# A change to a kernel

A Trainium2 kernel in raw Bass. Each change is traced through the code before it is run; then its result is given, and at the end why.

## The inputs

From the reference program:

~~~python
D_MODEL = 1024
BATCH = 1
SEQ = 256
DEPTH = 2
D_FF = 2816
MLA_HEADS = 4
MLA_Q_LORA = 384
MLA_KV_LORA = 256
MLA_NOPE = 128
MLA_ROPE = 64
MLA_V = 128
MLA_W = MLA_HEADS * MLA_V
MLSTM_HEADS = 4
MLSTM_DH = 128
MLSTM_W = MLSTM_HEADS * MLSTM_DH
MLSTM_CONV = 4
RET_HEADS = 4
RET_DH = 128
RET_W = RET_HEADS * RET_DH
N_BRANCH = 3
Q_BLOCK = 128
CHUNK = 128
ROPE_THETA = 10000.0
NORM_EPS = 1e-5
NEG_INF = -1e30
DN_ALPHA = (2 * DEPTH) ** 0.25
DN_BETA = (8 * DEPTH) ** -0.25
IN_SPLITS = (MLA_Q_LORA, MLA_KV_LORA, MLA_ROPE,
             MLSTM_W, MLSTM_W, MLSTM_W,
             MLSTM_HEADS, MLSTM_HEADS, MLSTM_W,
             RET_W, RET_W, RET_W, RET_W,
             N_BRANCH * D_MODEL)
IN_COLS = sum(IN_SPLITS)
kernel_name = 'hybrid_mla_mlstm_retention_macaron_deepnorm'
~~~

The reference program's inputs, by name, type and shape:

~~~text
x: float32 [1, 256, 1024]
positions: int32 [1, 256]
ffn1_w_gate: float32 [2, 1024, 2816]
ffn1_w_up: float32 [2, 1024, 2816]
ffn1_w_down: float32 [2, 2816, 1024]
ln1_g: float32 [2, 1024]
ln1_b: float32 [2, 1024]
w_in: float32 [2, 1024, 7880]
mla_q_norm_g: float32 [2, 384]
mla_w_uq: float32 [2, 384, 768]
mla_kv_norm_g: float32 [2, 256]
mla_w_ukv: float32 [2, 256, 1024]
mlstm_conv_w: float32 [2, 4, 1024]
mlstm_conv_b: float32 [2, 1024]
mlstm_gate_b: float32 [2, 8]
mlstm_norm_g: float32 [2, 512]
ret_norm_g: float32 [2, 512]
w_br_mla: float32 [2, 512, 1024]
w_br_mlstm: float32 [2, 512, 1024]
w_br_ret: float32 [2, 512, 1024]
gate_b: float32 [2, 3, 1024]
w_out: float32 [2, 1024, 1024]
ln2_g: float32 [2, 1024]
ln2_b: float32 [2, 1024]
ffn2_w_gate: float32 [2, 1024, 2816]
ffn2_w_up: float32 [2, 1024, 2816]
ffn2_w_down: float32 [2, 2816, 1024]
ln3_g: float32 [2, 1024]
ln3_b: float32 [2, 1024]
~~~

## The kernel

This version passes the check below. Parts that the changes do not touch are left out, as marked.

~~~python
from contextlib import ExitStack
import concourse.bass as bass
import numpy as np
from concourse import mybir
F32 = mybir.dt.float32
F32R = mybir.dt.float32r
I32 = mybir.dt.int32
ALU = mybir.AluOpType
ACT = mybir.ActivationFunctionType
AX = mybir.AxisListType
P = 128
DEPTH, SEQ, D_MODEL, D_FF = 2, 256, 1024, 2816
TT = SEQ // P
KC = D_MODEL // P
HEADS, DH = 4, 128
ROPE = 64
# ... lines 17 to 21 left out
MLA_SCALE = (DH + ROPE) ** -0.5
# ... lines 23 to 47 left out
CONST_SIZES = dict(ident=P, ones=P, mask=384, pmask=384, decay=HEADS * 384, sel=HEADS * P,
# ... lines 49 to 60 left out
def constants():
# ... lines 62 to 65 left out
    c[:, at["ones"]:at["ones"] + P] = 1.0
# ... lines 67 to 79 left out
    for n, half in enumerate((DH // 2, ROPE // 2)):
# ... lines 81 to 86 left out
def build(nc, a):
# ... lines 88 to 104 left out
    cos_r, sin_r, cos_m, sin_m = (tables[:, n, :] for n in range(4))
# ... lines 106 to 111 left out
    xf = sb("xf", [P, KC, SEQ])
    r_rows, r_y, r_b, r_qk, r_rq, r_rk = (region(n) for n in (3072, 24576, 15360, 8192, 4096, 4096))
    r_u2, r_mv = region(22656), region(4 * TT * HEADS * (DH + 1))
    stats = sb("stats", [P, TT, 2, 6])
    mv = sb("mv", [P, TT, 2])
    std = sb("std", [P, TT])
    rstd = sb("rstd", [P, TT])
    shift = sb("shift", [P, TT])
# ... lines 120 to 122 left out
    a_col = sb("a_col", [P, 2, TT, HEADS])
# ... lines 124 to 129 left out
    z = place("z", [P, TT, D_MODEL], F32, r_u2)
# ... lines 131 to 136 left out
    rv = place("rv", [P, TT, HEADS * DH], F32, r_u2)
    rg = place("rg", [P, HEADS, TT, DH], F32, r_u2 + 4096)
    rot = place("rot", [P, 2 * SEQ], F32, r_u2 + 8320)
# ... lines 140 to 151 left out
    hq = place("hq", [P, 2, 2, TT], F32, r_rows + 576)
# ... lines 153 to 164 left out
    q_nope = place("q_nope", [P, HEADS, SEQ], F32, r_b + 1024)
    k_nope = place("k_nope", [P, HEADS, SEQ], F32, r_b + 7168)
    v_mla = place("v_mla", [P, TT, HEADS * DH], F32, r_b + 11264)
    hn = place("hn", [P, 4, 2 * SEQ], F32, r_b)
    mo = place("mo", [P, HEADS, TT, DH], F32, r_b + 8192)
# ... lines 170 to 172 left out
    ml_v = place("ml_v", [P, TT, HEADS, DH + 1], F32, r_mv)
# ... lines 174 to 181 left out
    ps = ctx.enter_context(nc.psum_tensor("ps", [P, 8, 512], F32))
# ... lines 183 to 188 left out
    ident, ones = C("ident"), C("ones")
    square_loaded, const_loaded = sem("square_loaded"), sem("const_loaded")
    x_loaded, out_stored = [sem(f"x_loaded{t}") for t in range(TT)], sem("out_stored")
    w_loaded = [sem(f"w_loaded{s}") for s in range(RING)]
    c2_loaded = sem("c2_loaded")
    w_hi, w_lo, w_used = sem("w_hi"), sem("w_lo"), sem("w_used")
# ... lines 195 to 212 left out
    lat_std, lat_rstd, lat_scaled = sem("lat_std"), sem("lat_rstd"), sem("lat_scaled")
    lat_hi, lat_lo = sem("lat_hi"), sem("lat_lo")
    rot_copied, rot_parts, rotated = sem("rot_copied"), sem("rot_parts"), sem("rotated")
    conv_pad, conv_copied, conv_tap, qk_silu = sem("conv_pad"), sem("conv_copied"), sem("conv_tap"), sem("qk_silu")
    q_copied, k_copied, v_copied = sem("q_copied"), sem("k_copied"), sem("v_copied")
# ... lines 218 to 234 left out
    def done_no(n):
        return n + 1
# ... lines 237 to 246 left out
    def unit(ring, n, lo=0, size=None):
        if ring is whi:
# ... lines 249 to 259 left out
    for n in range(1, N_UNITS):
        assert n % RING == 0 or shift_of(n - 1) <= shift_of(n)
    def nth_ffn(l, w):
        return 2 * l + w
    def step_no(l, w, j):
        return nth_ffn(l, w) * NF + j + 1
    def gate_no(l, w, j):
        return nth_ffn(l, w) * (NF - 1) + j
    def up_no(l, w, j):
        return nth_ffn(l, w) * (NF - 2) + j
    def tile_no(stage, t):
        return stage * TT + t + 1
    def half_no(stage, t, half):
        return (stage * TT + t) * 2 + half + 1
    MIX_SIZE = ([2048] * 4 + [KC * C2] + [2048] * 4 + [QC * 384] * 2 + [VC * 1024]
                + [2048] * (MIX_FIXED - 12 + MIX_LOOP + MIX_OUT))
    def size_of(n):
        k = n % U_LAYER - MIX_BASE
        return MIX_SIZE[k] if 0 <= k < U_MIX else UNIT
    def flat(ap):
        return ap.rearrange("p a b -> p (a b)")
    def halves(ap):
        return ap.rearrange("p (a b) -> p a b", a=2)
    def twice(table):
        return table.unsqueeze(1).broadcast_to([P, 2, SEQ])
    PROJ = ["c0", "c1", "c2", "qk0", "qk1", "qk2", "qk3", "qn0", "qr", "qn1", "kn0", "kn1", "v0", "v1",
# ... lines 286 to 291 stand in the diff
    GATE_BANK, BRANCH_BANK = (4, 5), (6, 7)
    FFN_GATE, FFN_UP, TILE_BANK = 6, 4, (6, 4)
    block = ctx.enter_context(nc.Block())
    @block.sync
    def _(sp):
        for s, n in ((gates_ready, 1), (branch_added, 1)):
            sp.sem_inc(s, n)
        def load_x(t):
            sp.dma_start(z[:, t, :], a["x"][0, t * P:(t + 1) * P, :]).then_inc(x_loaded[t], 16)
        load_x(0)
        def load(n, src, shape):
            if n >= RING:
                sp.wait_ge(w_used, done_no(freed_by(n)))
            sp.dma_start(unit(raw, n).rearrange("p (a b) -> p a b", a=shape[0]), src)\
              .then_inc(w_loaded[n % RING], 16)
        def chunks(src):
            return src.rearrange("(k p) n -> p k n", p=P)
        def load_in(l, m, lo, n):
            load(l * U_LAYER + MIX_BASE + m, chunks(a["w_in"][l, :, lo:lo + n]), (KC, n))
        def load_half(l, m, lo, half):
            rows = slice(half * D_MODEL // 2, (half + 1) * D_MODEL // 2)
            load(l * U_LAYER + MIX_BASE + m, chunks(a["w_in"][l, rows, lo:lo + 512]), (KC // 2, 512))
        def ffn(l, w):
            base = l * U_LAYER + FFN_BASE[w]
            wg, wu, wd = (a[f"ffn{w + 1}_w_{n}"] for n in ("gate", "up", "down"))
            def cols(src, f):
# ... lines 318 to 320 left out
            if l == w == 0:
                for n, src in enumerate((cols(wg, 0), cols(wu, 0))):
                    dst = unit(raw, n).rearrange("p (a b) -> p a b", a=KC)
                    sp.dma_start(dst[:, 0:KC // 2, :], src[:, 0:KC // 2, :]).then_inc(half_loaded[n], 16)
                    sp.dma_start(dst[:, KC // 2:, :], src[:, KC // 2:, :]).then_inc(w_loaded[n], 16)
# ... lines 326 to 335 left out
        def mixer(l):
# ... lines 337 to 343 left out
            dst = unit(raw, n).rearrange("p (a b) -> p a b", a=KC)
            for c0, lo, width in ((0, 512, 192), (192, C_GATES, 32), (C2 - HEADS, C_GATES + HEADS, HEADS)):
                sp.dma_start(dst[:, :, c0:c0 + width], chunks(a["w_in"][l, :, lo:lo + width]))\
# ... lines 347 to 370 left out
        for i, dst in enumerate((g_row, b_row)):
            sp.dma_start(dst[:, :], a["ln_rows"][DEPTH - 1, 2, i, :].partition_broadcast(P)).then_inc(rows_loaded, 16)
        for half in range(2 * TT):
# ... lines 374 to 376 left out
        sp.wait_ge(out_stored, 2 * TT * 16)
    @block.gpsimd
    def _(pool):
# ... lines 380 to 386 left out
        for n in range(4):
# ... lines 388 to 390 left out
            pool.tensor_scalar(ang[:, :], pos_f[:, :], C("invf", 1, n // 2), None, ALU.mult).then_inc(angle_step, 1)
            pool.wait_ge(angle_step, s0 + 1)
            pool.tensor_scalar(turns[:, :], ang[:, :], 1 / TWO_PI, quarter, ALU.mult, ALU.add).then_inc(angle_step, 1)
# ... lines 394 to 397 left out
            for i, part in enumerate((PI_A, PI_B, PI_C)):
                pool.wait_ge(angle_step, s0 + 4 + 2 * i)
                pool.tensor_scalar(whole[:, :], turns[:, :], part, None, ALU.mult).then_inc(angle_step, 1)
# ... lines 401 to 407 left out
        for n in (1, 3):
            pool.tensor_scalar(tables[:, n, :], tables[:, n, :], C("sign", 1, n // 2), None,
                               ALU.mult).then_inc(sign_ready, 1)
    @block.scalar
    def _(act):
        def hi(n):
            if n % U_LAYER == MIX_BASE + 4:
                act.wait_ge(c2_loaded, (n // U_LAYER + 1) * 48)
            else:
                act.wait_ge(w_loaded[n % RING], load_no(n) * 16)
            act.activation(unit(whi, n), unit(raw, n), ACT.Copy).then_inc(w_hi, 1)
        def ffn(l, w):
# ... lines 420 to 427 left out
            def gate_of(j):
# ... lines 429 to 431 left out
                act.activation(halves(gsum[:, :]), ps[:, FFN_GATE:FFN_GATE + 2, SEQ:], ACT.Copy).then_inc(gate_part, 1)
# ... lines 433 to 439 left out
            def up_of(j):
                act.wait_ge(w_used, done_no(base + 3 * j))
                act.activation(halves(usum[:, :]), ps[:, FFN_UP:FFN_UP + 2, SEQ:], ACT.Copy).then_inc(up_part, 1)
            if nth:
                hi(base + 2)
            tile_silu(0)
            hi(base + 3)
            tile_silu(1)
            hi(base + 4)
            for j in range(1, NF):
                hi(base + 3 * j + 2)
                gate_of(j)
                silu_of(j)
                if base + 3 * j + 3 < N_UNITS:
                    hi(base + 3 * j + 3)
                if j < NF - 1:
                    up_of(j)
                if base + 3 * j + 4 < N_UNITS:
                    hi(base + 3 * j + 4)
        def scale_x(stage, t):
            act.wait_ge(rows_turned, half_no(stage, t, 1))
            tok = slice(t * P, (t + 1) * P)
            for k in range(4, KC):
                src = ps[:, 5, (k - 4) * P:(k - 3) * P]
                if stage == 0:
                    last = act.activation(xf[:, k, tok], src, ACT.Copy)
                else:
                    l, w = (stage - 1) // 3, (stage - 1) % 3
                    last = act.activation(xf[:, k, tok], src, ACT.Identity, bias=par_col(l, "ln_b", 8 * w + k),
                                          scale=par_col(l, "ln_g", 8 * w + k))
            last.then_inc(x_upper, 1)
        def layer_norm(l, w):
            turn = l * 3 + w
            act.activation(warm[:, :], C("eps", 1), ACT.Sqrt)
            for t in range(TT):
                act.wait_ge(ln_var, tile_no(turn, t))
                act.activation(std[:, t:t + 1], mv[:, t, 1:2], ACT.Sqrt,
                               bias=C("eps", 1, 1)).then_inc(ln_std, 1)
                if turn == 3 * DEPTH - 1:
                    continue
                act.wait_ge(ln_shift, tile_no(turn, t))
                act.activation(z[:, t, 512:], ps[:, 2 * t + 1, :], ACT.Identity, bias=shift[:, t:t + 1],
                               scale=rstd[:, t:t + 1]).then_inc(rows_up, 1)
                scale_x(turn + 1, t)
        def mixer(l):
            m0 = l * U_LAYER + MIX_BASE
# ... lines 486 to 492 stand in the diff
                return last
            def exps(h):
                act.wait_ge(s_negmax, l * 4 + (h + 1))
                for q, (c0, c1) in enumerate(((0, P), (P, 3 * P))):
                    last = act.activation(sc[:, h % 2, c0:c1], sc[:, h % 2, c0:c1], ACT.Exp,
                                          bias=mx[:, h, q:q + 1], accum_out=rowsum[:, h, q:q + 1])
                last.then_inc(s_exp, 1)
            def pt_copy(h):
                act.wait_ge(p_turned, l * 4 + (h + 1))
                copy(pt[:, h % 2, :], f"T{h}", 0, 384).then_inc(p_copied, 1)
            def bc_copy(p):
                act.wait_ge(bc_done, l * 2 + (p + 1))
                copy(flat(bc[:, 2 * p:2 * p + 2, :]), f"bc{p}").then_inc(bc_copied, 1)
            def decay(h):
                act.wait_ge(decay_arg, l * 4 + (h + 1))
                act.activation(sc[:, h % 2, :], sc[:, h % 2, :], ACT.Exp, scale=-1.0).then_inc(decay_ready, 1)
            def gates(dst, t, job, func):
                return act.activation(dst[:, :, t, :], ps[:, BANK[job], :].rearrange("p (h d) -> p h d", h=HEADS), func)
            def head_std(g):
                act.wait_ge(h_var, l * 4 + (2 * g + 2))
                act.activation(hsd[:, 2 * g:2 * g + 2, :], hmv[:, 2 * g:2 * g + 2, :, 1], ACT.Sqrt,
                               bias=C("eps", 1)).then_inc(h_std, 1)
            hi(m0 + 2)
            hi(m0 + 3)
            if l == 0:
                act.wait_ge(sign_ready, 2)
                act.activation(tables[:, :, :], tables[:, :, :], ACT.Sin).then_inc(sin_ready, 1)
            hi(m0 + 4)
            hi(m0 + 5)
            act.wait_ge(w_used, done_no(m0 + 2))
            copy(flat(lat[:, 0:2, :]), "c0").then_inc(lat_copied, 1)
            hi(m0 + 6)
            act.wait_ge(w_used, done_no(m0 + 3))
            copy(flat(lat[:, 2:4, :]), "c1").then_inc(lat_copied, 1)
            hi(m0 + 7)
            act.wait_ge(w_used, done_no(m0 + 4))
            copy(lat[:, 4, :], "c2", 0, SEQ).then_inc(lat_copied, 1)
            for p0 in (0, ROPE):
                copy(rot[p0:p0 + ROPE, 0:SEQ], "c2", SEQ, SEQ, src=slice(0, ROPE))
            for i in range(4):
                p0, p1 = 32 * i, 32 * (1 - i % 2)
                last = copy(rot_sw[p0:p0 + 32, 0:SEQ], "c2", SEQ, SEQ, src=slice(p1, p1 + 32))
            last.then_inc(rot_copied, 1)
            act.activation(row_i[:, :], ps[ROPE:ROPE + HEADS, BANK["c2"], SEQ:], ACT.Identity,
                           bias=par_col(l, "i_b", 0)[ROPE:ROPE + HEADS, :])
            act.activation(row_f[:, :], ps[96:96 + HEADS, BANK["c2"], SEQ:], ACT.Identity,
                           bias=par_col(l, "f_b", 0)[96:96 + HEADS, :]).then_inc(f_pre, 1)
            hi(m0 + 8)
            act.wait_ge(lat_summed, l + 1)
            act.activation(lat_rs[:, 0:SEQ], ps[:, BANK["rms"], 0:SEQ], ACT.Sqrt, scale=1.0 / Q_LORA, bias=C("eps", 1))
            act.activation(lat_rs[:, SEQ:], ps[:, BANK["rms"], SEQ:], ACT.Sqrt, scale=1.0 / KV_LORA,
                           bias=C("eps", 1)).then_inc(lat_std, 1)
            for i in range(4):
                act.wait_ge(w_used, done_no(m0 + 5 + i))
                act.activation(conv_in[:, 2 * i:2 * i + 2, CONV - 1:PADW], halves(ps[:, BANK[f"qk{i}"], :]),
                               ACT.Copy).then_inc(conv_copied, 1)
                hi(m0 + 9 + i)
# ... lines 550 to 562 stand in the diff
            exps(0)
            exps(1)
            hi(m0 + 15)
            act.wait_ge(f_abs, l + 1)
            act.activation(row_t[:, :], row_t[:, :], ACT.Exp, scale=-1.0).then_inc(f_exp, 1)
            act.wait_ge(f_exp, l + 1)
            act.activation(row_t[:, :], row_t[:, :], ACT.Ln, bias=C("one")[0:HEADS, :]).then_inc(f_log, 1)
            pt_copy(0)
            pt_copy(1)
            act.wait_ge(conv_tap, l * 32 + 32)
            act.activation(ml_qk[:, 4:8, :], ml_qk[:, 4:8, :], ACT.Silu).then_inc(qk_silu, 1)
            hi(m0 + 16)
            act.wait_ge(gm_row_ready, l + 1)
            act.activation(row_m[:, SEQ:], row_t[:, :], ACT.Exp, scale=-1.0).then_inc(floor_ready, 1)
            act.wait_ge(w_used, done_no(m0 + 12))
            act.wait_ge(rotated, l * 6 + 2)
            swap("rq0", 64).then_inc(rot_copied, 1)
            exps(2)
            exps(3)
            hi(m0 + 17)
            act.wait_ge(w_used, done_no(m0 + 13))
            act.wait_ge(rotated, l * 6 + 3)
            swap("rq1", 64).then_inc(rot_copied, 1)
            act.wait_ge(mla_done, l * 2 + 1)
            pt_copy(2)
            pt_copy(3)
            hi(m0 + 18)
            bc_copy(0)
            act.wait_ge(w_used, done_no(m0 + 14))
            act.wait_ge(rotated, l * 6 + 4)
            swap("rk0", 64).then_inc(rot_copied, 1)
            decay(0)
            decay(1)
            hi(m0 + 19)
            act.wait_ge(w_used, done_no(m0 + 15))
            act.wait_ge(rotated, l * 6 + 5)
            swap("rk1", 64).then_inc(rot_copied, 1)
            hi(m0 + 20)
            bc_copy(1)
            hi(m0 + 21)
            decay(2)
            decay(3)
            hi(m0 + 22)
            hi(m0 + 23)
            act.wait_ge(w_used, done_no(m0 + 19))
            for t in range(TT):
                gates(mo, t, f"mo{t}", ACT.Sigmoid).then_inc(mo_ready, 1)
            head_std(0)
            hi(m0 + 24)
            hi(m0 + 25)
            act.wait_ge(w_used, done_no(m0 + 21))
            for t in range(TT):
                gates(rg, t, f"rg{t}", ACT.Silu).then_inc(rg_ready, 1)
            head_std(1)
            for b in range(3):
                turn = l * 3 + b
                for h in range(2):
                    for i in range(3):
                        hi(m0 + 26 + 6 * b + 3 * h + i)
# ... lines 622 to 631 left out
            hi(m0 + 44)
            hi(m0 + 45)
# ... lines 634 to 644 left out
        hi(2)
# ... lines 646 to 655 left out
    def _(dve):
# ... lines 657 to 659 left out
        def ffn(l, w):
            base = l * U_LAYER + FFN_BASE[w]
            nth = nth_ffn(l, w)
            def tile_product(t):
# ... lines 664 to 669 left out
                dve.scalar_tensor_tensor(out=hid[:, part], in0=ps[:, TILE_BANK[t] + 1, 0:SEQ], scalar=0.5 / ALPHA,
                                         in1=silu[:, part], op0=ALU.mult, op1=ALU.mult).then_inc(tok_hid, 1)
# ... lines 672 to 676 left out
            def gate_sum(j):
                dve.wait_ge(gate_part, gate_no(l, w, j))
                dve.tensor_tensor(halves(gsum[:, :]), ps[:, FFN_GATE:FFN_GATE + 2, 0:SEQ], halves(gsum[:, :]), ALU.add)\
                   .then_inc(gate_summed, 1)
            def product(j):
                if j < NF - 1:
                    dve.wait_ge(up_part, up_no(l, w, j))
                    dve.tensor_tensor(halves(usum[:, :]), ps[:, FFN_UP:FFN_UP + 2, 0:SEQ], halves(usum[:, :]), ALU.add)\
# ... lines 685 to 692 left out
                dve.scalar_tensor_tensor(out=hid[:, :], in0=up, scalar=0.5 / ALPHA, in1=silu[:, :],
                                         op0=ALU.mult, op1=ALU.mult).then_inc(prod_done, 1)
# ... lines 695 to 720 left out
        def split_x(stage, t, half):
            part, tok = slice(4 * half, 4 * half + 4), slice(t * P, (t + 1) * P)
            dve.tensor_copy(xhi[:, part, tok], xf[:, part, tok]).then_inc(x_hi, 1)
            dve.wait_ge(x_hi, half_no(stage, t, half))
            dve.tensor_tensor(xlo[:, part, tok], xf[:, part, tok], xhi[:, part, tok].bitcast(F32),
                              ALU.subtract).then_inc(x_ready, 1)
        def scale_x(stage, t):
            dve.wait_ge(rows_turned, half_no(stage, t, 0))
            tok = slice(t * P, (t + 1) * P)
            if stage == 0:
                last = dve.tensor_copy(xf[:, 0:4, tok], ps[:, 4, :].rearrange("p (k n) -> p k n", k=4))
            else:
                l, w = (stage - 1) // 3, (stage - 1) % 3
                for k in range(4):
                    last = dve.tensor_scalar(xf[:, k, tok], ps[:, 4, k * P:(k + 1) * P], par_col(l, "ln_g", 8 * w + k),
                                             par_col(l, "ln_b", 8 * w + k), ALU.mult, ALU.add)
# ... lines 737 to 739 left out
        def layer_norm(l, w):
# ... lines 741 to 748 left out
            def aggregate(t):
                dve.wait_ge(ln_stats, turn * 4 + (2 * t + 2))
                dve.bn_aggr(mv[:, t, :], flat(stats[:, t, :, :])).then_inc(ln_var, 1)
# ... lines 752 to 755 left out
            def store_rows(t):
                dve.wait_ge(rows_loaded, 32)
                dve.wait_ge(ln_var, tile_no(turn, t))
                for c in range(2):
# ... lines 760 to 762 left out
                    dve.scalar_tensor_tensor(out=z[:, t, part], in0=ps[:, 2 * t + c, :], scalar=mv[:, t, 0:1],
                                             in1=g_row[:, part], op0=ALU.subtract, op1=ALU.mult).then_inc(rows_scaled, 1)
                for c in range(2):
                    part = slice(512 * c, 512 * c + 512)
                    dve.wait_ge(rows_scaled, 2 * t + c + 1)
                    dve.scalar_tensor_tensor(out=z[:, t, part], in0=z[:, t, part], scalar=rstd[:, t:t + 1],
                                             in1=b_row[:, part], op0=ALU.mult, op1=ALU.add).then_inc(out_ready, 1)
            def normalise(t):
                dve.scalar_tensor_tensor(out=shift[:, t:t + 1], in0=mv[:, t, 0:1], scalar=-1.0, in1=rstd[:, t:t + 1],
                                         op0=ALU.mult, op1=ALU.mult).then_inc(ln_shift, 1)
                dve.tensor_scalar(z[:, t, 0:512], ps[:, 2 * t, :], mv[:, t, 0:1], rstd[:, t:t + 1],
                                  ALU.subtract, ALU.mult).then_inc(rows_lo, 1)
# ... lines 775 to 777 left out
            if last_turn:
                store_rows(0)
                measure(2)
                measure(3)
                aggregate(1)
                store_rows(1)
                return
            invert(0)
            normalise(0)
            scale_x(turn + 1, 0)
            measure(2)
            dve.wait_ge(x_upper, tile_no(turn + 1, 0))
            split_x(turn + 1, 0, 1)
            measure(3)
            aggregate(1)
            invert(1)
            normalise(1)
            scale_x(turn + 1, 1)
            dve.wait_ge(x_upper, tile_no(turn + 1, 1))
            split_x(turn + 1, 1, 1)
        def mixer(l):
            m0 = l * U_LAYER + MIX_BASE
            def stt(out, in0, scalar, op0, in1, op1):
                return dve.scalar_tensor_tensor(out=out, in0=in0, scalar=scalar, in1=in1, op0=op0, op1=op1)
            def rotate(r, dst, cos, sin, n=2):
                def wide(x):
# ... lines 804 to 811 stand in the diff
                    for i in range(2):
                        r_h = slice(ROPE * i, ROPE * i + ROPE)
                        last = dve.tensor_tensor(q_rope[r_h, i::2, :], wide(rot)[r_h], wide(rot_sw)[r_h], ALU.add)
                    last.then_inc(rotated, 1)
                else:
                    dve.tensor_tensor(dst, wide(rot), wide(rot_sw), ALU.add).then_inc(rotated, 1)
            def conv(i):
                dve.wait_ge(conv_copied, l * 4 + (i + 1))
                dve.wait_ge(conv_pad, l + 1)
                for n, tap in enumerate(range(CONV - 1, -1, -1)):
                    for c, j in enumerate((2 * i, 2 * i + 1)):
                        col = par_col(l, "conv_w", 8 * tap + j)
                        shifted = conv_in[:, j, tap:tap + SEQ]
                        if n == 0:
                            dve.tensor_scalar(ml_qk[:, j, :], shifted, col, par_col(l, "conv_b", j),
                                              ALU.mult, ALU.add).then_inc(conv_tap, 1)
                        else:
                            dve.wait_ge(conv_tap, l * 32 + (8 * i + 2 * (n - 1) + c + 1))
                            stt(ml_qk[:, j, :], shifted, col, ALU.mult, ml_qk[:, j, :], ALU.add).then_inc(conv_tap, 1)
            def scores(h):
                dve.wait_ge(s_done, l * 4 + (h + 1))
                if h >= 2:
                    dve.wait_ge(p_turned, l * 4 + (h - 1))
                stt(sc[:, h % 2, :], ps[:, BANK[f"S{h}"], 0:384], MLA_SCALE, ALU.mult, C("mask"),
                    ALU.add).then_inc(s_masked, 1)
                dve.wait_ge(s_masked, l * 4 + (h + 1))
# ... lines 838 to 841 left out
                dve.tensor_scalar(mx[:, h, :], mx[:, h, :], -1.0, None, ALU.mult).then_inc(s_negmax, 1)
            def probs(h):
# ... lines 844 to 846 left out
                for q, (c0, c1) in enumerate(((0, P), (P, 3 * P))):
                    last = dve.tensor_scalar(sc[:, h % 2, c0:c1], sc[:, h % 2, c0:c1], rinv[:, h, q:q + 1],
                                             None, ALU.mult)
                last.then_inc(s_probs, 1)
            def split_y(n, src):
                hi_p, lo_p = (flat(t[:, n // 2, 2 * (n % 2):2 * (n % 2) + 2, :]) for t in (yhi, ylo))
# ... lines 853 to 869 left out
            def weigh(h):
                dve.wait_ge(ml_scored, l * 4 + (h + 1))
                dve.wait_ge(decay_ready, l * 4 + (h + 1))
                stt(sc[:, h % 2, :], ps[:, BANK[f"mS{h}"], 0:384], HEAD_SCALE, ALU.mult, sc[:, h % 2, :],
                    ALU.mult).then_inc(ml_probs, 1)
            def ml_scale(n):
                for i in range(2):
                    den = ps[:, BANK[f"mpv{2 * n + i}"], DH::SEQ]
                    dve.wait_ge(ml_summed, l * 4 + (2 * n + i + 1))
                    stt(hq[:, n, i, :], den, -1.0, ALU.mult, a_col[:, 1, :, 2 * n + i], ALU.max).then_inc(den_step, 1)
# ... lines 880 to 886 left out
                for i in range(2):
                    num = halves(ps[:, BANK[f"mpv{2 * n + i}"], :])[:, :, 0:DH]
                    dve.tensor_tensor(halves(hn[:, n, i * SEQ:(i + 1) * SEQ]), num,
                                      hq[:, n, i, :].unsqueeze(2).broadcast_to([P, TT, DH]), ALU.mult)\
# ... lines 891 to 907 left out
            def head_norm(n):
                dve.wait_ge(h_rstd, l * 2 + (n // 2 + 1))
                for k in range(4):
                    last = dve.tensor_scalar(hn[:, n, k * DH:(k + 1) * DH], head_rows(n, k), hmv[:, n, k, 0:1],
                                             hsd[:, n, k:k + 1], ALU.subtract, ALU.mult)
# ... lines 913 to 916 left out
                dve.tensor_tensor(hn[:, n, :], hn[:, n, :], gates, ALU.mult).then_inc(h_ready, 1)
            def gain_out(n):
                dve.wait_ge(h_turned, l * 4 + (n + 1))
                for i in range(2):
                    hd = 2 * (n % 2) + i
                    src, g = ps[:, BANK[f"hT{n}"], i * SEQ:(i + 1) * SEQ], par_col(l, "ml_g" if n < 2 else "rt_g", hd)
                    last = dve.tensor_scalar(yhi[:, 1 + n // 2, hd, :], src, g, None, ALU.mult)
                last.then_inc(y_hi, 1)
                dve.wait_ge(y_hi, l * 6 + (n + 3))
                for i in range(2):
                    hd = 2 * (n % 2) + i
                    src, g = ps[:, BANK[f"hT{n}"], i * SEQ:(i + 1) * SEQ], par_col(l, "ml_g" if n < 2 else "rt_g", hd)
                    last = stt(ylo[:, 1 + n // 2, hd, :], src, g, ALU.mult, yhi[:, 1 + n // 2, hd, :].bitcast(F32),
                               ALU.subtract)
                last.then_inc(y_lo, 1)
            def ret_probs(h):
# ... lines 933 to 935 left out
                stt(pt[:, h % 2, :], ps[:, BANK[f"rS{h}"], 0:384], HEAD_SCALE, ALU.mult,
                    C("decay", 384, 384 * h), ALU.mult).then_inc(rt_probs, 1)
            dve.memset(conv_in[:, :, 0:CONV - 1], 0.0).then_inc(conv_pad, 1)
            for i in range(2):
                dve.memset(q_rope[ROPE * i:ROPE * i + ROPE, 1 - i::2, :], 0.0)
# ... lines 941 to 945 left out
            for t in range(TT):
                dve.tensor_copy(ml_v[:, t, :, 0:DH], ps[:, BANK[f"mv{t}"], :].rearrange("p (h d) -> p h d", h=HEADS))\
                   .then_inc(v_copied, 1)
            lo(m0 + 5)
            for i in range(3):
                part = slice(2 * i, min(2 * i + 2, QC + VC))
                dve.wait_ge(lat_copied, l * 3 + (i + 1))
                dve.tensor_tensor(lat_sq[:, part, :], lat[:, part, :], lat[:, part, :],
                                  ALU.mult).then_inc(lat_squared, 1)
                dve.wait_ge(lat_squared, l * 3 + (i + 1))
                c, more = ((0, 1), (0, 2), (3, 4))[i]
                dve.tensor_tensor(lat_sq[:, c, :], lat_sq[:, c, :], lat_sq[:, more, :], ALU.add).then_inc(lat_added, 1)
                if i < 2:
                    lo(m0 + 6 + i)
            rotate(0, k_rope[:, :], cos_m, sin_m, 1)
            lo(m0 + 8)
            dve.wait_ge(lat_std, l + 1)
            dve.reciprocal(lat_rs[:, :], lat_rs[:, :]).then_inc(lat_rstd, 1)
            dve.wait_ge(lat_rstd, l + 1)
            for c in range(QC + VC):
                g = par_col(l, "q_g", c) if c < QC else par_col(l, "kv_g", c - QC)
                last = stt(lat[:, c, :], lat[:, c, :], g, ALU.mult,
                           lat_rs[:, 0:SEQ] if c < QC else lat_rs[:, SEQ:], ALU.mult)
            last.then_inc(lat_scaled, 1)
            dve.wait_ge(lat_scaled, l + 1)
            dve.tensor_copy(lhi[:, :, :], lat[:, :, :]).then_inc(lat_hi, 1)
            dve.wait_ge(lat_hi, l + 1)
            dve.tensor_tensor(llo[:, :, :], lat[:, :, :], lhi[:, :, :].bitcast(F32), ALU.subtract).then_inc(lat_lo, 1)
            conv(0)
            lo(m0 + 9)
            conv(1)
# ... lines 977 to 984 stand in the diff
                dve.tensor_copy(v_mla[:, t, :], ps[:, BANK[f"v{t}"], :]).then_inc(v_copied, 1)
            scores(0)
            scores(1)
            dve.wait_ge(f_pre, l + 1)
            stt(row_t[:, :], row_f[:, :], -1.0, ALU.mult, row_f[:, :], ALU.max).then_inc(f_abs, 1)
            probs(0)
            probs(1)
            lo(m0 + 14)
            conv(3)
            lo(m0 + 15)
            dve.wait_ge(f_log, l + 1)
            dve.memset(row_m[:, SEQ:], 0.0)
            stt(row_f[:, :], row_f[:, :], 0.0, ALU.min, row_t[:, :], ALU.subtract).then_inc(log_f, 1)
            dve.wait_ge(log_f, l + 1)
            dve.tensor_tensor_scan(row_t[:, :], row_f[:, :], row_m[:, SEQ:], 0.0, ALU.add,
                                   ALU.add).then_inc(g_row_ready, 1)
            dve.wait_ge(g_row_ready, l + 1)
            dve.tensor_tensor(row_i[:, :], row_i[:, :], row_t[:, :], ALU.subtract).then_inc(a_row_ready, 1)
            dve.wait_ge(a_row_ready, l + 1)
            dve.tensor_tensor_scan(row_m[:, 0:SEQ], row_i[:, :], row_i[:, :], 0.0, ALU.max,
                                   ALU.max).then_inc(m_row_ready, 1)
            dve.wait_ge(m_row_ready, l + 1)
            dve.tensor_tensor(row_t[:, :], row_t[:, :], row_m[:, 0:SEQ], ALU.add).then_inc(gm_row_ready, 1)
            y_mla(0)
            scores(2)
# ... lines 1010 to 1012 left out
            rotate(2, rq[:, 0:2, :], cos_r, sin_r)
# ... lines 1014 to 1016 left out
            dve.tensor_copy(a_col[:, :, :, :].rearrange("p c t h -> p (c t h)"),
                            ps[:, BANK["aT"], 0:2 * TT * HEADS]).then_inc(a_copied, 1)
            rotate(3, rq[:, 2:4, :], cos_r, sin_r)
# ... lines 1020 to 1025 left out
            rotate(4, rk[:, 0:2, :], cos_r, sin_r)
            lo(m0 + 19)
            ml_scale(0)
            rotate(5, rk[:, 2:4, :], cos_r, sin_r)
# ... lines 1030 to 1036 left out
            for t in range(TT):
                dve.tensor_copy(rv[:, t, :], ps[:, BANK[f"rv{t}"], :]).then_inc(v_copied, 1)
# ... lines 1039 to 1054 left out
            for b in range(3):
                turn = l * 3 + b
                for h in range(2):
# ... lines 1058 to 1068 left out
                    for c in range(2):
                        part = gate[:, 2 * c:2 * c + 2, :]
                        dst = merged[:, 4 * h + 2 * c:4 * h + 2 * c + 2, :]
                        if b == 0:
                            stt(dst, halves(ps[:, BRANCH_BANK[c], :]), 1.0 / ALPHA, ALU.mult, part, ALU.mult)\
                                .then_inc(branch_added, 1)
                        else:
                            stt(part, halves(ps[:, BRANCH_BANK[c], :]), 1.0 / ALPHA, ALU.mult, part, ALU.mult)\
                                .then_inc(gate_used, 1)
                    for c in range(2):
                        if b:
                            dst = merged[:, 4 * h + 2 * c:4 * h + 2 * c + 2, :]
                            dve.wait_ge(gate_used, l * 8 + (4 * b + 2 * h + c - 3))
                            dve.wait_ge(branch_added, turn * 4 + (2 * h + c - 2))
                            dve.tensor_tensor(dst, dst, gate[:, 2 * c:2 * c + 2, :], ALU.add).then_inc(branch_added, 1)
# ... lines 1084 to 1123 left out
    def _(pe):
# ... lines 1125 to 1149 left out
        def seed(t, half):
            for k in range(4 * half, 4 * half + 4):
                pe.matmul(ps[:, 2 * t + half, (k % 4) * P:(k % 4 + 1) * P], xf[:, k, t * P:(t + 1) * P],
# ... lines 1153 to 1162 left out
        def two_chunks(bank, n, width=256, n_k=KC, xh=x_h, xl=x_l):
# ... lines 1164 to 1222 left out
        def ffn(l, w):
# ... lines 1224 to 1250 left out
            def tile_up(t):
                out, halves_k = ps[:, TILE_BANK[t] + 1, 0:SEQ], (range(0, KC // 2), range(KC // 2, KC))
                wh, wl = slot(base + 1, FB)
                for x in (xhi, xlo):
                    for half, kks in enumerate(halves_k):
# ... lines 1256 to 1259 left out
                        tile_pass(out, wh, x, t, kks, 0, start=x is xhi and half == 0)
# ... lines 1261 to 1275 left out
            for j in range(1, NF):
# ... lines 1277 to 1284 left out
                if j == 1:
                    pe.wait_ge(tok_hid, tile_no(nth, 1))
                    for c in range(2):
                        for t in range(TT):
# ... lines 1289 to 1313 left out
        def mixer(l):
            m0 = l * U_LAYER + MIX_BASE
            stage = l * 3 + 1
            def project(m, job):
                pe.wait_ge(w_lo, done_no(m0 + m))
                two_chunks(BANK[job], m0 + m).then_inc(w_used, 1)
            def values_half(m, jobs, half):
                pe.wait_ge(w_lo, done_no(m0 + m))
                for t, job in enumerate(jobs):
                    for kk in range(KC // 2):
                        last = tile_columns(ps[:, BANK[job], :], m0 + m, kk, half * KC // 2 + kk, t,
# ... lines 1325 to 1328 left out
            def mla_scores(h):
                out = ps[:, BANK[f"S{h}"], :]
                for q, (lo_c, hi_c, n) in enumerate(((0, P, P), (P, 3 * P, SEQ))):
                    tok = slice(q * P, (q + 1) * P)
                    pe.matmul(out[:, lo_c:hi_c], q_nope[:, h, tok], k_nope[:, h, 0:n], start=True, stop=False)
# ... lines 1334 to 1354 left out
            def ret_values(p):
                for i in range(2):
                    pe.wait_ge(rt_probs, l * 4 + (2 * p + i + 1))
                    outs = [ps[:, BANK[f"rpv{p}"], (2 * i + t) * DH:(2 * i + t + 1) * DH] for t in range(TT)]
                    cols = slice((2 * p + i) * DH, (2 * p + i + 1) * DH)
                    last = token_values(outs, pt[:, i, :], [rv[:, t, cols] for t in range(TT)])
                last.then_inc(rt_summed, 1)
            def key_scores(job, q, k, h):
                out = ps[:, BANK[job], :]
# ... lines 1364 to 1369 left out
            def ml_values(h):
                outs = [ps[:, BANK[f"mpv{h}"], t * SEQ:t * SEQ + DH + 1] for t in range(TT)]
                pe.wait_ge(ml_probs, l * 4 + (h + 1))
                token_values(outs, sc[:, h % 2, :], [ml_v[:, t, h, :] for t in range(TT)]).then_inc(ml_summed, 1)
            def spread(p):
                pe.wait_ge(zeros_ready, 1)
                for i in range(2):
                    last = pe.matmul(ps[:, BANK[f"bc{p}"], i * SEQ:(i + 1) * SEQ], C("sel", P, (2 * p + i) * P),
                                     rows_all[:, 0:SEQ], start=True, stop=True)
                last.then_inc(bc_done, 1)
            def head_turn(n):
                pe.wait_ge(h_ready, l * 4 + (n + 1))
                for k in range(4):
                    last = pe.transpose(ps[:, BANK[f"hT{n}"], k * P:(k + 1) * P], hn[:, n, k * DH:(k + 1) * DH], ident)
                last.then_inc(h_turned, 1)
            def first_values(t, half):
                out, kks, first = ps[:, BANK[f"mv{t}"], :], range(4 * half, 4 * half + 4), 4 * half
                wh, wl = slot(m0 + half, 512)
                pe.wait_ge(w_lo, done_no(m0 + half))
                pe.wait_ge(x_hi, half_no(stage, t, half))
                tile_pass(out, wh, xhi, t, kks, first, start=half == 0)
                if t == 0 and half == 1:
                    turn_rows(stage, 1)
                pe.wait_ge(x_ready, half_no(stage, t, half))
                tile_pass(out, wh, xlo, t, kks, first)
                return tile_pass(out, wl, xhi, t, kks, first, stop=half == 1)
            first_values(0, 0)
# ... lines 1397 to 1402 stand in the diff
            pe.wait_ge(v_copied, l * 6 + 1)
            features(ps[:, BANK["c2"], 0:SEQ], m0 + 4, C2, slice(0, P), x_h, x_l, KC)
            last = features(ps[0:C2 - P, BANK["c2"], SEQ:], m0 + 4, C2, slice(P, C2), x_h, x_l, KC)
            last.then_inc(w_used, 1)
            pe.wait_ge(v_copied, l * 6 + 2)
            project(5, "qk0")
            pe.wait_ge(lat_added, l * 3 + 3)
            pe.matmul(ps[:, BANK["rms"], 0:SEQ], ones, lat_sq[:, 0, :], start=True, stop=True)
            pe.matmul(ps[:, BANK["rms"], SEQ:], ones, lat_sq[:, QC, :], start=True, stop=True).then_inc(lat_summed, 1)
            pe.wait_ge(lat_copied, l * 3 + 1)
            project(6, "qk1")
            pe.wait_ge(lat_copied, l * 3 + 2)
            project(7, "qk2")
            pe.wait_ge(f_pre, l + 1)
            project(8, "qk3")
            pe.wait_ge(lat_lo, l + 1)
            q_h, q_l = latent(0)
            for i in range(2):
                k = m0 + 9 + i
                pe.wait_ge(w_lo, done_no(k))
                if i == 0:
                    pe.wait_ge(conv_copied, l * 4 + 2)
                else:
                    pe.wait_ge(conv_copied, l * 4 + 3)
                two_chunks(BANK[f"qn{i}"], k, 384, QC, q_h, q_l)
                features(ps[:, BANK["qr"], i * SEQ:(i + 1) * SEQ], k, 384, slice(2 * P, 3 * P), q_h, q_l, QC)\
                    .then_inc(w_used, 1)
            k = m0 + 11
            k_h, k_l = latent(QC)
            pe.wait_ge(w_lo, done_no(k))
            for i in range(2):
                if i == 0:
                    pe.wait_ge(conv_copied, l * 4 + 4)
                else:
                    pe.wait_ge(q_copied, l * 2 + 1)
                for c in range(2):
                    last = features(ps[:, BANK[f"kn{i}"], c * SEQ:(c + 1) * SEQ], k, 1024,
# ... lines 1440 to 1450 stand in the diff
                                 wv[0][:, kk, :, P:256], wv[1][:, kk, :, P:256], kk == 0, kk == VC - 1)
            last.then_inc(w_used, 1)
            pe.wait_ge(rotated, l * 6 + 2)
            pe.wait_ge(k_copied, l * 2 + 1)
# ... lines 1455 to 1462 stand in the diff
            pe.wait_ge(s_masked, l * 4 + 1)
            mla_values(0)
            pe.wait_ge(s_masked, l * 4 + 2)
# ... lines 1466 to 1472 stand in the diff
            pe.wait_ge(p_copied, l * 4 + 2)
            pe.wait_ge(floor_ready, l + 1)
            for c, rows in enumerate((row_i, row_m[:, SEQ:])):
                for t in range(TT):
                    pos = (c * TT + t) * HEADS
                    last = pe.matmul(ps[:, BANK["aT"], pos:pos + HEADS], rows[:, t * P:(t + 1) * P],
                                     ident[0:HEADS, 0:HEADS], start=True, stop=True)
            last.then_inc(a_turned, 1)
            pe.wait_ge(s_masked, l * 4 + 3)
# ... lines 1482 to 1488 stand in the diff
            mla_values(1)
            pe.wait_ge(qk_silu, l * 2 + 2)
            pe.wait_ge(p_copied, l * 4 + 4)
            ml_scores(0)
            ml_scores(1)
            pe.wait_ge(rot_copied, l * 6 + 4)
            values_half(16, ("rv0", "rv1"), 0)
            pe.wait_ge(ones_set, l + 1)
            pe.wait_ge(bc_copied, l * 2 + 1)
            ml_values(0)
            pe.wait_ge(y_lo, l * 6 + 2)
            ml_values(1)
            spread(1)
            values_half(17, ("rv0", "rv1"), 1)
            ml_scores(2)
            pe.wait_ge(bc_copied, l * 2 + 2)
            ml_scores(3)
            pe.wait_ge(rot_copied, l * 6 + 6)
            values_half(18, ("mo0", "mo1"), 0)
            pe.wait_ge(h_scaled, l * 4 + 1)
            ml_values(2)
            pe.wait_ge(h_scaled, l * 4 + 2)
            ml_values(3)
            pe.wait_ge(rotated, l * 6 + 6)
            ret_scores(0)
            ret_scores(1)
            values_half(19, ("mo0", "mo1"), 1)
            pe.wait_ge(h_scaled, l * 4 + 3)
            pe.wait_ge(v_copied, l * 6 + 6)
            ret_values(0)
            ret_scores(2)
            ret_scores(3)
            values_half(20, ("rg0", "rg1"), 0)
            pe.wait_ge(h_scaled, l * 4 + 4)
            ret_values(1)
            values_half(21, ("rg0", "rg1"), 1)
            for b in range(3):
                turn = l * 3 + b
                for h in range(2):
                    for i in range(2):
                        k = m0 + 22 + 6 * b + 3 * h + i
                        pe.wait_ge(w_lo, done_no(k))
# ... lines 1531 to 1536 stand in the diff
                            head_turn(2 * h + 1)
                    k = m0 + 24 + 6 * b + 3 * h
                    pe.wait_ge(w_lo, done_no(k))
                    if h and b:
                        pe.wait_ge(gate_used, l * 8 + (4 * b - 2))
                    elif h:
                        pe.wait_ge(branch_added, turn * 4 + 3)
                        pe.matmul(ps[:, BRANCH_BANK[0], 0:SEQ], ones, xf[:, 0, :], start=True, stop=True)
                    else:
                        pe.wait_ge(branch_added, turn * 4 + 1)
                        pe.wait_ge(rg_ready, l * 2 + 2)
                        pe.wait_ge(y_lo, l * 6 + (2 * b + 2))
                    for c in range(4):
                        last = features(ps[:, BRANCH_BANK[c // 2], (c % 2) * SEQ:(c % 2 + 1) * SEQ], k, 512,
                                        slice(c * P, (c + 1) * P), lambda kk: yhi[:, b, kk, :],
                                        lambda kk: ylo[:, b, kk, :], HEADS)
                    last.then_inc(w_used, 1)
            def merged_chunks(i):
                def pick(kk, t):
                    return mhi[:, 2 * i + kk, t * P:(t + 1) * P], mlo[:, 2 * i + kk, t * P:(t + 1) * P]
                return pick
            for i in range(MIX_OUT):
                k = m0 + 40 + i
                pe.wait_ge(w_lo, done_no(k))
                pe.wait_ge(m_lo, l * 4 + (i + 1))
                if i == 0:
                    for t in range(TT):
# ... lines 1564 to 1579 left out
def lay_out(inputs):
# ... lines 1581 to 1584 left out
    uq = np.asarray(inputs["mla_w_uq"]).reshape(DEPTH, Q_LORA, 2, 2, DH + ROPE)
    a["mla_w_uq"] = np.concatenate([uq[..., :DH].reshape(DEPTH, Q_LORA, 2, 2 * DH),
                                    uq[..., DH:].reshape(DEPTH, Q_LORA, 2, 2 * ROPE)], axis=3)\
# ... lines 1588 to 1597 left out
    parts = dict(
# ... lines 1599 to 1605 left out
        i_b=rows_as_column(gate_b[:, :HEADS], ROPE), f_b=rows_as_column(gate_b[:, HEADS:], 96))
# ... lines 1607 to 1621 left out
~~~

## The check

Each version is built for the chip and then run in the instruction-level simulator with its race detector on. The run must end, and the outputs must be finite and agree with the reference within bounds. A version can fail by a data race, a semaphore race, a deadlock, NaN or inf, wrong values, a read of memory that it has not written, or a refusal by the build. The simulator fills memory that was never written with NaN and refuses most reads of bytes that still belong to an earlier tile. The race detector takes semaphore waits and drains, with what follows from them, as order. Queue order serves between TensorE's matmuls and transposes, except in the row-tile case below; on another engine it does not order a compute instruction's write after an earlier compute instruction's read, whatever the distance. It also counts as data races, when nothing orders them, two engines on one PSUM bank and 32-partition quadrant, reads included; two matmuls from different row tiles of one tiling mode into one bank and quadrant; and two Pool instructions in which different Q7 cores both read or both write the same 16 partitions, the cores being counted from each operand's start partition. A wait on an engine's compute instruction covers its earlier compute instructions. Most reads of SBUF or PSUM bytes last written under another tensor's name are refused, padding included.

## Change 1, to the kernel above

~~~diff
--- before.py
+++ after.py
@@ -286,6 +286,7 @@
             "rq0", "rq1", "rk0", "rk1", "rv0", "rv1", "mo0", "mo1", "rg0", "rg1"]
     SMALL = ["rms", "S0", "S1", "T0", "T1", "pv0", "S2", "S3", "pv1", "T2", "T3", "bc0"]
     BANK = {n: 4 + i % 4 for i, n in enumerate(PROJ)} | {n: i % 4 for i, n in enumerate(SMALL)}
+    BANK |= {"v0": 3, "v1": 0}
     BANK |= {"mv0": 6, "mv1": 7, "aT": 0, "mS0": 1, "mS1": 2, "mpv0": 3, "mpv1": 0, "bc1": 1, "mS2": 2, "mS3": 1,
              "mpv2": 3, "mpv3": 0, "rS0": 2, "rS1": 1, "rpv0": 3, "rS2": 2, "rS3": 1, "rpv1": 0,
              "hT0": 2, "hT1": 1, "hT2": 3, "hT3": 0}
@@ -486,7 +487,8 @@
             def copy(dst, job, lo=0, n=512, func=ACT.Copy, src=slice(0, P)):
                 return act.activation(dst, ps[src, BANK[job], lo:lo + n], func)
             def swap(job, half):
-                copy(rot[:, :], job)
+                if half == ROPE:
+                    copy(rot[:, :], job)
                 for p0 in range(0, P, half):
                     p1 = p0 ^ half
                     last = copy(rot_sw[p0:p0 + half, :], job, src=slice(p1, p1 + half))
@@ -550,13 +552,13 @@
             act.wait_ge(w_used, done_no(m0 + 9))
             copy(flat(q_nope[:, 0:2, :]), "qn0").then_inc(q_copied, 1)
             act.wait_ge(w_used, done_no(m0 + 10))
-            copy(flat(q_nope[:, 2:4, :]), "qn1").then_inc(q_copied, 1)
             act.wait_ge(rotated, l * 6 + 1)
             swap("qr", 32).then_inc(rot_copied, 1)
-            hi(m0 + 13)
+            copy(flat(q_nope[:, 2:4, :]), "qn1").then_inc(q_copied, 1)
             act.wait_ge(k_done, l + 1)
             copy(flat(k_nope[:, 0:2, :]), "kn0").then_inc(k_copied, 1)
             copy(flat(k_nope[:, 2:4, :]), "kn1").then_inc(k_copied, 1)
+            hi(m0 + 13)
             hi(m0 + 14)
             act.wait_ge(conv_tap, l * 32 + 16)
             act.activation(ml_qk[:, 0:4, :], ml_qk[:, 0:4, :], ACT.Silu).then_inc(qk_silu, 1)
@@ -804,8 +806,12 @@
                     return halves(x[:, :]) if n == 2 else x[:, 0:SEQ]
                 factors = [twice(t) if n == 2 else t for t in (cos, sin)]
                 dve.wait_ge(sin_ready, 1)
-                dve.wait_ge(rot_copied, l * 6 + (r + 1))
-                dve.tensor_tensor(wide(rot), wide(rot), factors[0], ALU.mult)
+                if dst is None:
+                    dve.wait_ge(rot_copied, l * 6 + (r + 1))
+                    dve.tensor_tensor(wide(rot), halves(ps[:, BANK["qr"], :]), factors[0], ALU.mult)
+                else:
+                    dve.wait_ge(rot_copied, l * 6 + (r + 1))
+                    dve.tensor_tensor(wide(rot), wide(rot), factors[0], ALU.mult)
                 dve.tensor_tensor(wide(rot_sw), wide(rot_sw), factors[1], ALU.mult).then_inc(rot_parts, 1)
                 dve.wait_ge(rot_parts, l * 6 + (r + 1))
                 if dst is None:
@@ -977,8 +983,8 @@
             lo(m0 + 10)
             lo(m0 + 11)
             conv(2)
+            rotate(1, None, cos_m, sin_m)
             lo(m0 + 12)
-            rotate(1, None, cos_m, sin_m)
             lo(m0 + 13)
             dve.wait_ge(w_used, done_no(m0 + 11))
             for t in range(TT):
@@ -1397,6 +1403,7 @@
             first_values(0, 1)
             first_values(1, 0).then_inc(w_used, 1)
             first_values(1, 1).then_inc(w_used, 1)
+            pe.matmul(ps[:, BANK["rms"], 0:SEQ], ones, xf[:, 0, :], start=True, stop=True)
             project(2, "c0")
             project(3, "c1")
             pe.wait_ge(w_lo, done_no(m0 + 4))
@@ -1440,11 +1447,8 @@
                                     slice(256 * (2 * i + c), 256 * (2 * i + c) + P), k_h, k_l, VC)
             last.then_inc(k_done, 1)
             wv = [t.rearrange("p k (h n) -> p k h n", n=256) for t in slot(k, 1024)]
-            for t in (1, 0):
-                if t == 0:
-                    pe.wait_ge(rot_copied, l * 6 + 2)
-                else:
-                    pe.wait_ge(q_copied, l * 2 + 2)
+            pe.wait_ge(lat_std, l + 1)
+            for t in range(TT):
                 tok = slice(t * P, (t + 1) * P)
                 for kk in range(VC):
                     last = tile3(ps[:, BANK[f"v{t}"], :], lhi[:, QC + kk, tok], llo[:, QC + kk, tok],
@@ -1455,8 +1459,8 @@
             mla_scores(0)
             mla_scores(1)
             project(12, "rq0")
+            pe.wait_ge(v_copied, l * 6 + 4)
             mla_turn(0)
-            pe.wait_ge(lat_std, l + 1)
             mla_turn(1)
             pe.wait_ge(k_copied, l * 2 + 2)
             project(13, "rq1")
@@ -1466,7 +1470,7 @@
             mla_scores(2)
             pe.wait_ge(p_copied, l * 4 + 1)
             mla_scores(3)
-            pe.wait_ge(v_copied, l * 6 + 3)
+            pe.wait_ge(rotated, l * 6 + 2)
             project(14, "rk0")
             pe.wait_ge(y_lo, l * 6 + 1)
             mla_turn(2)
@@ -1482,7 +1486,7 @@
             mla_turn(3)
             pe.wait_ge(s_masked, l * 4 + 4)
             spread(0)
-            pe.wait_ge(v_copied, l * 6 + 4)
+            pe.wait_ge(q_copied, l * 2 + 2)
             project(15, "rk1")
             pe.wait_ge(a_copied, l + 1)
             pe.wait_ge(p_copied, l * 4 + 3)
@@ -1531,6 +1535,8 @@
                         pe.wait_ge(gates_ready, turn * 4 + (2 + i if h else 1))
                         if b == h == 0:
                             pe.wait_ge(mo_ready, l * 2 + i + 1)
+                            if i == 0:
+                                pe.matmul(ps[:, BANK["rS2"], 0:SEQ], ones, xf[:, 0, :], start=True, stop=True)
                         two_chunks(GATE_BANK[i], k).then_inc(w_used, 1)
                         if b == 0 and i == 1:
                             head_turn(2 * h)
~~~

### Trace

1. Hunks in order.
- `BANK |= {"v0": 3, "v1": 0}` moves the two MLA value outputs from banks 4 and 5.
- `swap` writes `rot` only when `half == ROPE`.
- ACT puts `swap("qr", 32)` before the `qn1` copy, and `hi(m0 + 13)` after both `kn` copies.
- `rotate` with `dst is None` reads `ps[:, BANK["qr"], :]` in place of `rot`.
- DVE runs `rotate(1, ...)` before `lo(m0 + 12)`.
- PE gains a matmul into bank `rms`, from `ones` and `xf[:, 0, :]`.
- The value loop waits on `lat_std`; its `rot_copied` and `q_copied` waits go.
- `mla_turn(0)` gains `v_copied` l*6+4, and the later `lat_std` wait goes.
- `rk0` waits `rotated` l*6+2; `rk1` waits `q_copied` l*2+2.
- PE gains a second such matmul into bank `rS2`.

2. Banks. `PROJ` order with `4 + i % 4` gives c0 4, c1 5, c2 6, qk0 7, qk1 4, qk2 5, qk3 6, qn0 7, qr 4, qn1 5, kn0 6, kn1 7, rq0 6, rq1 7, rk0 4, rk1 5. `SMALL` gives rms 0, S0 1, S1 2, T0 3, T1 0, pv0 1, S2 2, S3 3. The later `|=` dict does not name v0 or v1, so they stay at 3 and 0.

3. Is bank 0 free when v1 is written? Its prior tenant is `rms`, read by ACT in two Sqrt activations, the second with `.then_inc(lat_std, 1)`. PE now executes `pe.wait_ge(lat_std, l + 1)` before the loop, and that increment covers the first Sqrt. The Trainium skill's PSUM page says any two different engines on one bank and quadrant collide, reads included, so this wait is what matters, and it is present.

4. Is bank 3 free when v0 is written? Earlier in the layer it held the rows of t=1, upper half: `ps[:, 2 * t + 1, :]` read by ACT with `rows_up`, and before that by the DVE statistics that feed `ln_var`. PE must turn `z[:, 1, 512:]` before x of t=1 exists; `first_values(1, 1)` waits `x_hi` for stage, t=1, half=1, which descends from ACT's `scale_x` after that very `rows_up` instruction on ACT's queue. That chain holds without the omitted lines of `turn_rows`.

5. Who takes banks 3 and 0 next? `mla_turn(0)` writes T0 in bank 3 and `mla_turn(1)` T1 in bank 0. `v_copied` counts mv0, mv1, v0, v1, rv0, rv1 per layer, so l*6+4 means both v copies are finished. Between the v matmuls and that wait PE touches banks 1, 2 and 6 only. DVE reads banks 3 and 0 after `w_used` of m0+11, which sits on the last v matmul. No collision.

6. Does that new wait close a cycle? DVE before the copies: `conv(2)`, `rotate(1)`, `lo(12)`, `lo(13)`, `w_used` m0+11. `rotate(1)` needs `rot_copied` l*6+2, from ACT after `w_used` m0+10 and `rotated` l*6+1; PE's unit m0+10 needs `lo(10)`, issued earlier, and `conv_copied` 3, from ACT's conv loop. `lo(13)` needs `hi(13)`, which ACT now issues after `k_done`. `k_done` needs `lo(11)`, before `conv(2)`, plus `conv_copied` 4 and `q_copied` l*2+1, the qn0 copy ahead of the swap. PE's `project(12)` needs `lo(12)`, ahead of the v copies. None of these waits looks forward, so the order drains.

7. `rotate(1)` reads bank 4 from DVE. Who else is there? PE's two `qr` halves end with the `w_used` of m0+9 and m0+10; ACT waits m0+10, then makes four reads into `rot_sw` and increments `rot_copied`. DVE waits for 2 (l=0) or 8 (l=1), so ACT has finished. ACT then goes to banks 5, 6, 7. PE returns to bank 4 only with rk0, after `rotated` l*6+2. The operand is legal: one PSUM fp32 input, an SBUF table, an SBUF output, all `[P, 2, 256]`.

8. `rot` is now written by DVE at this point. Does that write race with the reads of `rotate(0)`, also on DVE? Queue order alone would not serve. ACT waits `rotated` l*6+1, on the final add of `rotate(0)`, before the swap whose `rot_copied` DVE awaits, so the order goes through ACT. All 512 columns are written, so the following add reads nothing stale; `rot_parts` on the second multiply covers the first. Other tenants of those bytes were fenced by ACT's waits at the same place, inherited through `rot_copied`. The value is the same product, cos times the copied qr. The calls with half 64 still copy `rot`.

9. Scores for heads 2 and 3 read `q_nope[:, 2:4, :]`, whose direct wait left the v loop. PE waits `k_copied` l*2+1 before the first scores; on ACT the kn0 copy follows the qn1 copy, and a wait on an engine's compute instruction covers its earlier compute instructions. Ordered. `q_rope` is covered by `rotated` l*6+2.

10. rk1 takes bank 5, last held by qn1: `q_copied` l*2+2 is its copy. rq0 in bank 6 follows kn0 under `k_copied` 1, and rq1 in bank 7 follows kn1 under `k_copied` 2. `mla_values(0)` needs `v_mla`, already covered by `v_copied` 4. The `v_mla` write by DVE now follows `hi(13)`, hence the qn1 and kn copies, at least as late as formerly.

11. First added matmul, bank 0 columns 0 to 255. Bank 0 was the t=0 lower rows, read by `normalise(0)`, ahead on DVE of the `x_hi` increments that PE has waited for; ACT's first `lat_std` read comes after `lat_summed`, following the real `rms` matmuls on PE. Those start afresh with `start=True`, so the dummy sum is discarded. Its operand `xf[:, 0, :]` was written by DVE's `scale_x` for t=0 and t=1, both before `x_hi` of (1, 0), awaited in `first_values(1, 0)`. fp32 `ones` against fp32 data matches the existing `rms` matmul.

12. Second added matmul, bank 2. Its last reader is `ret_probs(2)`. `ret_values(1)` waits `rt_probs` l*4+3 and l*4+4 earlier on PE, so the read is done. `head_turn(0)` then overwrites all four transposed blocks of hT0 at i == 1, and `gain_out(0)` reads after `h_turned`. `xf` is still intact; its next writers follow `rows_turned`, later on PE.

13. Weighing. No deadlock, stale read or bank overlap remains from the traced lines. The riskiest new access is the DVE read of `qr` in bank 4 together with its write of `rot`, closed by `dve.wait_ge(rot_copied, l * 6 + (r + 1))` and, for rk0, by `pe.wait_ge(rotated, l * 6 + 2)`. The omitted bodies of `lo`, `turn_rows` and `mla_turn` leave a small doubt. The forecast is a pass.

Verdict before the run: it passes the check (chance of passing: 90 in 100).

### Result

The version passed the check.

## Why change 1 passed

A near version failed with a data race:

~~~text
PsumBankConflict: PSUM bank conflict (core 0): DVE READ(ps) and the earlier Activation READ(ps) both use PSUM bank 4, partitions 0-31, and nothing orders them: the earlier instruction is Activation instruction #122 and engine DVE is only synchronized with Activation instructions through #117.
Prior Instruction I-931 : ACT Activation out=[dt.float32@rot_sw_80_set+16384:[[512, 32], [1, 512]]] in=[dt.float32@ps_set+2048:[[4096, 32], [1, 512]], 0, 1, 0] func=ActivationFunctionType.Copy 
[cut]
~~~

From that version to this one:

~~~diff
--- before.py
+++ after.py
@@ -808,7 +808,6 @@
                 dve.wait_ge(sin_ready, 1)
                 if dst is None:
-                    dve.wait_ge(w_used, done_no(m0 + 10))
+                    dve.wait_ge(rot_copied, l * 6 + (r + 1))
                     dve.tensor_tensor(wide(rot), halves(ps[:, BANK["qr"], :]), factors[0], ALU.mult)
-                    dve.wait_ge(rot_copied, l * 6 + (r + 1))
                 else:
                     dve.wait_ge(rot_copied, l * 6 + (r + 1))
@@ -1472,5 +1471,5 @@
             pe.wait_ge(p_copied, l * 4 + 1)
             mla_scores(3)
-            pe.wait_ge(rot_copied, l * 6 + 2)
+            pe.wait_ge(rotated, l * 6 + 2)
             project(14, "rk0")
             pe.wait_ge(y_lo, l * 6 + 1)
~~~

The place most easily broken is bank 4 while `qr` sits there. ACT's `swap("qr", 32)` reads it four times into `rot_sw`, and DVE now reads the same bank directly in `halves(ps[:, BANK["qr"], :])`. Two engines on one bank and quadrant conflict even when both only read; the PSUM skill page says so, and the check states it.

The line that keeps it right is `dve.wait_ge(rot_copied, l * 6 + (r + 1))` ahead of that multiply. With r = 1 it asks for 2 or 8, the count raised by the last of the four swap reads, and that wait covers the earlier three.

The near version waited there on `done_no(m0 + 10)` of `w_used`, and on `rot_copied` only after the multiply. `w_used` shows that PE has finished writing `qr`, but says nothing of ACT's reads. Its message matches: ACT #122, a Copy from offset 2048 (4 × 512, bank 4), partitions 0-31, into `rot_sw` from partition 32 (16384 / 512), the swap's second copy, while DVE was synchronized only through #117.

ACT itself then moves to banks 5, 6 and 7, and PE re-enters bank 4 with `rk0` only after `rotated` l*6+2.

On a chip. No chip run of this version is shown, and a pass in the simulator leaves that open.

The trace in hindsight. Step 7 decided it: four swap reads, a wait for 2 (l=0) or 8 (l=1), then ACT in banks 5, 6 and 7, all of which recount. Step 5's banks 1, 2 and 6 and step 12's `rt_probs` l*4+3 and l*4+4 also recount.

Step 7 could have added that `pe.wait_ge(rotated, l * 6 + 2)` already stands before `mla_scores(0)`.

Step 8's "Other tenants of those bytes were fenced" rests on left-out lines, as do the parts of steps 5 and 6 that lean on `mla_turn` and `lo`; step 4's chain through `x_upper` and `x_hi` is printed. The pass settles these doubts for the simulator.

To carry over. When a copy is dropped so that a second engine reads a PSUM bank directly, check that its wait covers the other engine's reads of that bank and quadrant, and not just the matmul that filled it.
